# A change to a kernel

A Trainium2 kernel in raw Bass. Each change is traced through the code before it is run; then its result is given, and at the end why.

## The inputs

From the reference program:

~~~python
D_MODEL = 1024
BATCH = 1
SEQ = 256
DEPTH = 2
N_MIXERS = 2
N_RET_LAYERS = (DEPTH + 1) // 2
N_CONV_LAYERS = DEPTH // 2
RET_HEADS = D_MODEL // 256
RET_QK_DIM = D_MODEL // RET_HEADS
RET_V_DIM = 2 * D_MODEL // RET_HEADS
RET_CHUNK = 128
ROPE_BASE = 10000.0
CONV_WIDTH = 31
FF_DIM = 7 * D_MODEL // 2
N_EXPERTS = 8
TOP_K = 2
EPS = 1e-6
kernel_name = "hybrid_retention_conformer_moe"
_drawn_inputs = setup_inputs
def setup_inputs(seed: int = 0) -> dict:
    key = jax.random.key(seed)
    ks = jax.random.split(key, 20)
    f32 = jnp.float32
    D, F, E = D_MODEL, FF_DIM, N_EXPERTS
    ret_in = 2 * RET_HEADS * RET_QK_DIM + 2 * RET_HEADS * RET_V_DIM
    ret_v = RET_HEADS * RET_V_DIM
    def nrm(k, shape, fan_in):
        return jax.random.normal(k, shape, f32) * (fan_in ** -0.5)
    def gain(k, shape):
        return 1.0 + 0.02 * jax.random.normal(k, shape, f32)
    def bias(k, shape):
        return 0.02 * jax.random.normal(k, shape, f32)
    return {
        "x": jax.random.normal(ks[0], (BATCH, SEQ, D), f32),
        "positions": jnp.broadcast_to(jnp.arange(SEQ, dtype=jnp.int32)[None, :], (BATCH, SEQ)),
        "norm_mix_g": gain(ks[1], (DEPTH, D)),
        "norm_ffn_g": gain(ks[2], (DEPTH, D)),
        "final_norm_g": gain(ks[3], (D,)),
        "ret_w_in": nrm(ks[4], (N_RET_LAYERS, D, ret_in), D),
        "ret_w_out": nrm(ks[5], (N_RET_LAYERS, ret_v, D), ret_v),
        "conv_w_pw1": nrm(ks[6], (N_CONV_LAYERS, D, 2 * D), D),
        "conv_b_pw1": bias(ks[7], (N_CONV_LAYERS, 2 * D)),
        "conv_w_dw": nrm(ks[8], (N_CONV_LAYERS, CONV_WIDTH, D), CONV_WIDTH),
        "conv_b_dw": bias(ks[9], (N_CONV_LAYERS, D)),
        "conv_ln_g": gain(ks[10], (N_CONV_LAYERS, D)),
        "conv_ln_b": bias(ks[11], (N_CONV_LAYERS, D)),
        "conv_w_pw2": nrm(ks[12], (N_CONV_LAYERS, D, D), D),
        "conv_b_pw2": bias(ks[13], (N_CONV_LAYERS, D)),
        "ffn_w_gu": nrm(ks[14], (N_RET_LAYERS, D, 2 * F), D),
        "ffn_w_down": nrm(ks[15], (N_RET_LAYERS, F, D), F),
        "moe_w_router": nrm(ks[16], (N_CONV_LAYERS, D, E), D),
        "moe_w_gu": nrm(ks[17], (N_CONV_LAYERS, E, D, 2 * F), D),
        "moe_w_down": nrm(ks[18], (N_CONV_LAYERS, E, F, D), F),
    }
def setup_inputs(seed=0):
    import zlib
    import numpy as np
    out = dict(_drawn_inputs(seed))
    spreads = {}
    factors = {'final_norm_g': 9.07,
     'conv_b_pw1': 3.942,
     'conv_ln_g': 2.844,
     'conv_ln_b': 6.661,
     'conv_b_pw2': 4.827}
    for name, (base, spread) in spreads.items():
        noise = np.random.default_rng([zlib.crc32(name.encode()), seed]).standard_normal(out[name].shape)
        drawn = base * np.exp(spread * noise) if base else spread * noise
        out[name] = __import__('jax').numpy.asarray(drawn.astype(out[name].dtype))
    for name, factor in factors.items():
        out[name] = (out[name] * factor).astype(out[name].dtype)
    return out
~~~

## The kernel

This version passes the check below. Parts that the changes do not touch are left out, as marked.

~~~python
import numpy as np
import concourse.bass as bass
from concourse import mybir
from contextlib import ExitStack
SEQ, D, P = 256, 1024, 128
TILES = SEQ // P
HEADS, DQK, DV = 4, 256, 512
FF, NE = 3584, 8
TAPS = 31
EPS = 1e-6
BANK = 512
DC = D // P
RAW, SPLIT = 6, 3
# ... lines 14 to 20 left out
B_MOE = B_PW2 + 4
# ... lines 22 to 26 left out
HALF = P // 2
# ... lines 28 to 37 left out
def trunk(nc, x, positions, norm_mix_g, norm_ffn_g, final_norm_g, ret_w_in, ret_w_out, conv_w_pw1,
# ... lines 39 to 41 left out
    ALU, ACT, AX = mybir.AluOpType, mybir.ActivationFunctionType, mybir.AxisListType
    ctx = ExitStack()
    with ctx:
        ctx.enter_context(nc.allow_non_contiguous_dma(reason="small vectors"))
        cursor = [(nc.sbuf_base + 63) // 64 * 64]
        def at(name, shape, dt, where=None):
            size = int(np.prod(shape[1:])) * 4
            off = cursor[0] if where is None else where
            if where is None:
                cursor[0] += (size + 63) // 64 * 64
            assert off + size <= nc.sbuf_usable_end, (name, off + size)
            return nc.alloc_sbuf_tensor_at(name, shape, dt, offset=off)
# ... lines 54 to 56 left out
        res = at("res", [P, TILES, D], f32)
# ... lines 58 to 65 left out
        ident, earlier, ones, iota, fold, share = (mats[:, i, :] for i in range(6))
# ... lines 67 to 73 left out
        rstd = at("rstd", [P, 2], f32)
# ... lines 75 to 126 left out
        hT32 = at("hT32", [P, DC, SEQ], f32, conv_at + 16384)
        m_at = conv_at + 24576
        yh = at("yh", [P, 2, D], f32r, m_at)
        yl = at("yl", [P, 2, D], f32r, m_at + 8192)
        spare = [at("spare0", [P, BLK], f32, m_at), at("spare1", [P, BLK], f32, conv_at + 8192),
                 at("spare2", [P, BLK], f32, m_at + 8192), at("spare3", [P, BLK], f32, conv_at + 16384)]
        ring = raw + spare
        onehot = at("onehot", [P, TILES, 2 * P], f32r, m_at + 16384)
        onehotT = at("onehotT", [P, 2, SEQ], f32r, m_at + 18432)
        identr = at("identr", [P, P], f32r, m_at + 20480)
        wr = at("wr", [P, DC, NE], f32, m_at + 20992)
        route = at("route", [P, NE * NE + 2 * NE], f32, m_at + 26048)
        perm = at("perm", [P, NE, NE], f32, m_at + 20992)
# ... lines 140 to 146 stand in the diff
        comb = at("comb", [P, TILES, NE + 1], f32, m_at + 23232)
        plan = at("plan", [P, 3, NE + 1], i32, m_at + 23360)
        planf = at("planf", [P, 6, NE], f32, m_at + 23488)
        slot = at("slot", [P, NE, 2 * TILES, 2], f32, m_at + 23680)
        zeros = at("zeros", [P, BANK], f32r, m_at + 24000)
        z_rows = nc.dram_tensor("z_rows", (SEQ + 1, D), f32, kind="Internal").ap()
        table = nc.dram_tensor("slot_table", (2 * NE * P, 1), f32, kind="Internal").ap()
        by_slot = table.rearrange("(p n) o -> p (n o)", p=P)
        xg = at("xg", [P, 4, D], f32, conv_at)
        fill = at("fill", [P, 2 * NE], f32, m_at + 21248)
        token = at("token", [P, 3], f32, m_at + 21312)
        row_of = at("row_of", [P, NE, 2], i32, m_at + 21376)
        mark = at("mark", [P, TILES, NE], f32, m_at + 21632)
        twice = at("twice", [P, NE], f32, m_at + 21696)
        both = at("both", [P, TILES], f32, m_at + 21760)
        cell = at("cell", [P, 2, TILES], f32, m_at + 21824)
        second = at("second", [P, 2, TILES], f32, m_at + 21888)
        address = at("address", [P, 2, TILES], i32, m_at + 21952)
        doubled = at("doubled", [P, NE, 2], f32, m_at + 22016)
        low = at("low", [P, NE, 2], f32, m_at + 22080)
        folded = at("folded", [P, NE, 2], f32, m_at + 22144)
# ... lines 168 to 176 left out
        X = [xx[:, :, 0, :], xx[:, :, 1, :], xb0, xb1]
        bank = [ctx.enter_context(nc.psum_tensor(f"bank{i}", [P, BANK], f32)) for i in range(8)]
        def sem(name):
            return ctx.enter_context(nc.semaphore(name))
# ... lines 181 to 186 left out
        L = {n: sem(f"ld_{n}") for n in ("x0", "x1", "pos", "gain0", "gain1", "gain2", "gain3", "gain4", "mats", "ident",
# ... lines 188 to 190 left out
        rstd_done = sem("rstd_done")
# ... lines 192 to 195 left out
        zT_done = sem("zT_done")
# ... lines 197 to 215 left out
        res_done = sem("res_done")
# ... lines 217 to 247 left out
        hT32_done = sem("hT32_done")
        hT32b_done = sem("hT32b_done")
        lg_ps = sem("lg_ps")
        lg_max = sem("lg_max")
        ex_done = sem("ex_done")
        sel_done = sem("sel_done")
        rank_ps = sem("rank_ps")
        plan_done = sem("plan_done")
        moe_set = sem("moe_set")
# ... lines 257 to 260 left out
        onehot_done = sem("onehot_done")
# ... lines 262 to 275 left out
        rows2_in = sem("rows2_in")
        side_rows_in = sem("side_rows_in")
        gate1_out = sem("gate1_out")
# ... lines 279 to 286 stand in the diff
        order_done = sem("order_done")
        sorted_done = sem("sorted_done")
        side_onehot_done = sem("side_onehot_done")
# ... lines 290 to 307 left out
        dve_seq = sem("dve_seq")
# ... lines 309 to 313 left out
        DOWN = [[bank[4], bank[5]], [bank[6], bank[7]]]
# ... lines 315 to 321 left out
        SCAT_LAST = [bank[0], bank[2], bank[4], bank[5]]
# ... lines 323 to 334 left out
        def landings(block, six=0):
# ... lines 336 to 339 left out
            count = block // RAW + 1 + split_in_two
# ... lines 341 to 366 left out
        def _(sp):
            for t in range(TILES):
                sp.dma_start(res[:, t, :], x[0, t * P:(t + 1) * P, :]).then_inc(L[f"x{t}"], 16)
            def load(base, src, six=0):
# ... lines 371 to 373 left out
                if before >= 0:
                    sp.wait_ge(lo_done, before + 1 + 6 * six)
                elif place == RAW:
                    sp.wait_ge(lnb_ps, 1)
# ... lines 378 to 384 stand in the diff
                return w[half * 512:(half + 1) * 512, bass.ds(col, BANK)].rearrange("(c p) n -> p c n", p=P)
            def rows(w, row):
                return w[bass.ds(row, 256), :].rearrange("(c p) n -> p c n", p=P)
            for n in range(12):
                for half in range(2):
                    load(2 * n + half, cols(ret_w_in[0], half, n * BANK))
                if n == 0:
                    sp.dma_start(posi[:, :], positions[0].rearrange("(t p) -> p t", p=P)).then_inc(L["pos"], 16)
                    sp.dma_start(freq[:, :], c_freq.partition_broadcast(P)).then_inc(L["freq"], 16)
                    for i, w in enumerate((conv_b_dw, conv_ln_g, conv_ln_b)):
                        sp.dma_start(small[i * DC:(i + 1) * DC, :], w[0].rearrange("(c p) -> c p", p=P)).then_inc(L["small"], 16)
                    sp.dma_start(small[3 * DC:5 * DC, :], conv_b_pw1[0].rearrange("(c p) -> c p", p=P)).then_inc(L["small"], 16)
                    sp.dma_start(small[5 * DC:6 * DC, :], norm_ffn_g[1].rearrange("(c p) -> c p", p=P)).then_inc(L["small"], 16)
# ... lines 398 to 414 left out
            for b in range(8):
                q, half = b // 2, b % 2
                sp.wait_ge(lo_done, B_PW1 + b - RAW + 1)
# ... lines 418 to 478 left out
            for t in range(TILES):
                for h in range(2):
                    sp.wait_ge(z_done, 16 + 2 * t + h + 1)
                    cols = slice(h * BANK, (h + 1) * BANK)
                    sp.dma_start(out[0, t * P:(t + 1) * P, cols], z[:, t, cols]).then_inc(out_done, 16)
            sp.wait_ge(out_done, 64)
        @block.gpsimd
        def _(pool):
# ... lines 487 to 490 left out
            def root(k):
                for t in range(TILES):
                    pool.wait_ge(ms_done, 2 * k + t + 1)
                    nc.gpsimd.tensor_tensor(rstd[:, t:t + 1], ms[:, t:t + 1], mhalf[:, 0:1], ALU.pow).then_inc(rstd_done, 1)
# ... lines 495 to 503 left out
            for g in range(GROUPS):
                nc.gpsimd.memset(phases[g][:, 0:PAD // 2], 0.0).then_inc(pad_set, 1)
# ... lines 506 to 512 stand in the diff
            nc.gpsimd.memset(tot[:, 2:3], 0.0).then_inc(scat_ps, 2)
            nc.gpsimd.memset(plan[:, 0:2, 0:1], 0).then_inc(moe_set, 1)
# ... lines 515 to 517 left out
            def build_onehot(dst, place):
                for h in range(2):
                    for n in range(2 * TILES):
                        at_ = n % 2 * P + h * HALF
# ... lines 522 to 524 left out
            seq = [0]
            def own(ins):
                seq[0] += 1
                ins.then_inc(pool_seq, 1)
                pool.wait_ge(pool_seq, seq[0])
# ... lines 530 to 535 left out
            for k in range(2):
                for t in range(TILES):
                    nc.gpsimd.indirect_dma_start(out=table, out_offset=bass.IndirectOffsetOnAxis(ap=address[:, k, t:t + 1], axis=0),
                                                 in_=token[:, t:t + 1], in_offset=None).then_inc(table_done, 16)
# ... lines 540 to 557 left out
            def later_plan():
# ... lines 559 to 565 left out
                nc.gpsimd.tensor_copy(plan[:, 0, 2:NE + 1], planf[:, 0, 1:NE]).then_inc(order_done, 1)
# ... lines 567 to 571 left out
            for h in range(2):
                nc.gpsimd.dma_start(flat[1][h * HALF:(h + 1) * HALF, :], by_slot[0:HALF, :]).then_inc(table_read, 16)
# ... lines 574 to 583 left out
            for place in range(1, SIDE):
# ... lines 585 to 594 left out
                build_onehot(onehot, place).then_inc(onehot_done, 1)
# ... lines 596 to 602 left out
        def _(act):
            seq = [0]
            def own(ins):
                seq[0] += 1
                ins.then_inc(act_seq, 1)
                act.wait_ge(act_seq, seq[0])
            act.dma_start(mats[:, 0, :], c_mats[:, 0, :]).then_inc(L["ident"], 16)
            act.dma_start(gains[0:1, 0, :], norm_mix_g[0:1, :]).then_inc(L["gain0"], 16)
            act.dma_start(mats[:, 1:6, :], c_mats[:, 1:6, :]).then_inc(L["mats"], 16)
            def squares(k, tiles=range(TILES)):
                for t in tiles:
                    if k == 0:
# ... lines 615 to 621 stand in the diff
                base, six = absolute(base, six)
                place = home(base, six)
                act.wait_ge(landed_in[place], 16 * landings(base, six) + 16 * six)
                if base >= SPLIT:
                    act.wait_ge(whi_read, base - SPLIT + 1 + 6 * six)
                    act.wait_ge(lo_done, base - SPLIT + 1 + 6 * six)
                nc.scalar.activation(whi[base % SPLIT][:, :], ring[place][:, :], ACT.Copy).then_inc(hi_done, 1)
            def xh_evac(k, tiles=range(TILES)):
                for t in tiles:
                    for q in range(2):
                        act.wait_ge(zT_done, 4 * k + 2 * t + q + 1)
                        nc.scalar.activation(xh[:, 4 * q:4 * q + 4, t, :],
                                             bank[2 * t + q][:, :].rearrange("p (c n) -> p c n", c=4),
                                             ACT.Copy).then_inc(xh_done, 1)
# ... lines 636 to 650 left out
            for n in range(1, 12):
                hi(2 * n)
                hi(2 * n + 1)
                if n == 1:
                    act.wait_ge(small_ps, 1)
                    nc.scalar.activation(smallT[:, :], bank[4][:, 256:304], ACT.Copy).then_inc(small_sb, 1)
                    nc.scalar.activation(wdwT[:, :], bank[4][:, 0:248], ACT.Copy).then_inc(small_sb, 1)
# ... lines 658 to 665 left out
            for h in range(HEADS):
                act.wait_ge(qkT_done, 2 * h + 1)
                nc.scalar.activation(qT[:, 2 * h:2 * h + 2, :], bank[QKT[2 * h]][:, :].rearrange("p (c n) -> p c n", c=2),
                                     ACT.Copy).then_inc(qTc, 1)
# ... lines 670 to 675 left out
            def oTh_evac(h):
                for t in range(TILES):
                    act.wait_ge(oT_ps, 2 * h + t + 1)
                    nc.scalar.activation(oTh[:, 4 * h:4 * h + 4, t * P:(t + 1) * P],
                                         bank[6 + t][:, :].rearrange("p (c n) -> p c n", c=4), ACT.Copy).then_inc(oTh_done, 1)
# ... lines 681 to 825 left out
            for t in range(TILES):
                act.wait_ge(lnr_done, 1)
                nc.scalar.activation(diag[:, t, :], ident, ACT.Copy, scale=lnv[:, 1, t:t + 1]).then_inc(lnd_done, 1)
            for c in range(DC):
                act.wait_ge(yn_done, c + 1)
                own(nc.scalar.activation(y[:, c, :], y[:, c, :], ACT.Silu, bias=smallT[:, 2 * DC + c:2 * DC + c + 1],
                                         scale=smallT[:, DC + c:DC + c + 1]))
                nc.scalar.activation(xh[:, c, :, :], y[:, c, :].rearrange("p (t n) -> p t n", t=TILES), ACT.Copy).then_inc(vh_done, 1)
# ... lines 834 to 854 stand in the diff
            nc.scalar.activation(warm[:, 0:1], smallT[:, 0:1], ACT.Silu)
            act.wait_ge(zn_done, 2)
            for t in range(TILES):
                act.dma_start(z_rows[t * P:(t + 1) * P, :], z[:, t, :]).then_inc(z_stored, 16)
            def xh_gathered(e, banks=bank):
                for q in range(2):
                    act.wait_ge(gather_ps, 2 * e + q + 1)
                    nc.scalar.activation(xh[:, 4 * q:4 * q + 4, 0, :], banks[q][:, :].rearrange("p (c n) -> p c n", c=4),
                                         ACT.Copy).then_inc(xeh_done, 1)
# ... lines 864 to 869 left out
            def ohT_evac(e, tiles):
                act.wait_ge(ohT_ps, e + 1)
                nc.scalar.activation(onehotT[:, 0:tiles, :],
                                     bank[6][:, 0:tiles * SEQ].rearrange("p (s n) -> p s n", s=tiles),
                                     ACT.Copy).then_inc(ohT_done, 1)
            def y_hi(used):
                act.wait_ge(pe_done, used)
                for n in range(2):
                    nc.scalar.activation(yh[:, 0, n * BANK:(n + 1) * BANK], DOWN[0][n][:, :], ACT.Copy).then_inc(yh_done, 1)
# ... lines 879 to 988 left out
            def turned(s, kind):
                if kind == FEW:
# ... lines 991 to 993 left out
                    nc.scalar.activation(up_sum, halves_of(bank[2])[0], ACT.Copy).then_inc(hid_done, 1)
# ... lines 995 to 1035 left out
            def side_y_hi():
                act.wait_ge(side_done, 1)
                act.wait_ge(tile1_free, 2 * MAINS)
                for n in range(2):
                    nc.scalar.activation(yh[:, 0, n * BANK:(n + 1) * BANK], SIDE_DOWN[0][n][:, :], ACT.Copy).then_inc(yh_done, 1)
                nc.scalar.activation(yh[:, 1, :], acc[:, :], ACT.Copy).then_inc(side_yh_done, 1)
# ... lines 1042 to 1048 left out
                    plain_step(s + 4 + j, kind, six + j)
                hidden_hi(s + STEPS, kind)
            def main_onehotT_out(i):
# ... lines 1052 to 1057 stand in the diff
                if part == 0:
                    few_front(e)
                for i in steps_of(part):
# ... lines 1061 to 1158 left out
        def _(dve):
            seq = [0]
            def own(ins):
                seq[0] += 1
                ins.then_inc(dve_seq, 1)
                dve.wait_ge(dve_seq, seq[0])
# ... lines 1165 to 1174 left out
            def normalise(k, t, halves=(0, 1)):
                dve.wait_ge(L[f"gain{k}"], 16)
                dve.wait_ge(rstd_done, 2 * k + t + 1)
                for h in halves:
                    cols = slice(h * BANK, (h + 1) * BANK)
# ... lines 1180 to 1195 left out
            def normalise_first(t):
                dve.wait_ge(gain_ps, 1)
                dve.wait_ge(rstd_done, t + 1)
                for h in range(2):
                    cols = slice(h * BANK, (h + 1) * BANK)
# ... lines 1201 to 1268 left out
            def head(h):
# ... lines 1270 to 1278 left out
                for t in range(TILES):
                    m = 2 * h + t
                    nc.vector.scalar_tensor_tensor(o[:, h, t, :], bank[OB[h] + t][:, :], mv[:, m, 0:1], sg[:, h, t, :],
                                                   ALU.subtract, ALU.mult).then_inc(o_free, 1)
            def oTl_evac(h):
                for t in range(TILES):
                    dve.wait_ge(oTh_done, 2 * h + t + 1)
                    nc.vector.tensor_tensor(oTl[:, 4 * h:4 * h + 4, t * P:(t + 1) * P],
                                            bank[6 + t][:, :].rearrange("p (c n) -> p c n", c=4),
                                            oTh[:, 4 * h:4 * h + 4, t * P:(t + 1) * P].bitcast(f32),
                                            ALU.subtract).then_inc(oTl_done, 1)
# ... lines 1290 to 1308 left out
            def residual(n, used, banks=DOWN):
                for t in range(TILES):
# ... lines 1311 to 1314 left out
                    for h in range(2):
                        cols = slice(h * BANK, (h + 1) * BANK)
                        last = nc.vector.tensor_tensor(res[:, t, cols], banks[t][h][:, :], res[:, t, cols], ALU.add)
                    last.then_inc(res_done, 1)
# ... lines 1319 to 1323 left out
            def add_banks(t, banks):
                for h in range(2):
                    cols = slice(h * BANK, (h + 1) * BANK)
                    last = nc.vector.tensor_tensor(res[:, t, cols], banks[t][h][:, :], res[:, t, cols], ALU.add)
# ... lines 1328 to 1334 stand in the diff
            lo(B_FFN)
            dve.wait_ge(half_down, 1)
            add_banks(0, DOWN_R)
            times_gain(1, 0)
            dve.wait_ge(pe_done, B_FFN)
            add_banks(1, DOWN_R)
            times_gain(1, 1)
# ... lines 1342 to 1371 left out
            def vl(c):
                dve.wait_ge(vh_done, c + 1)
                nc.vector.tensor_tensor(xl[:, c, :, :], y[:, c, :].rearrange("p (t n) -> p t n", t=TILES),
                                        xh[:, c, :, :].bitcast(f32), ALU.subtract).then_inc(vl_done, 1)
# ... lines 1376 to 1433 left out
            count = [0]
# ... lines 1435 to 1481 left out
            dve.wait_ge(L["wr"], 16)
# ... lines 1483 to 1485 left out
            for c in range(DC):
                nc.vector.tensor_tensor(y[:, c, :], y[:, c, :], bank[0][:, 0:SEQ], ALU.subtract).then_inc(yc_done, 1)
# ... lines 1488 to 1502 left out
            for t in range(TILES):
                last = nc.vector.tensor_tensor(res[:, t, :], res[:, t, :], bias2[:, :], ALU.add)
# ... lines 1505 to 1578 stand in the diff
                for q in range(2):
                    dve.wait_ge(xeh_done, 2 * e + q + 1)
# ... lines 1581 to 1586 stand in the diff
            more = w64[:, 0, 0, :].rearrange("p (a b) -> p a b", a=NE)
            tied = w64[:, 0, 1, :].rearrange("p (a b) -> p a b", a=NE)
            nc.vector.tensor_tensor(more, of_f, of_e, ALU.is_gt)
            own(nc.vector.tensor_tensor(tied, of_f, of_e, ALU.is_equal))
            own(nc.vector.tensor_tensor(tied, tied, before, ALU.mult))
            own(nc.vector.tensor_tensor(more, more, tied, ALU.add))
            own(nc.vector.reduce_sum(planf[:, 5, :], more, AX.X))
            own(nc.vector.tensor_tensor(perm[:, :, :], planf[:, 5, :].unsqueeze(1).to_broadcast([P, NE, NE]),
# ... lines 1595 to 1618 left out
            def y_lo(e):
                for n in range(2):
                    dve.wait_ge(yh_done, 2 * e + n + 1)
                    cols = slice(n * BANK, (n + 1) * BANK)
                    nc.vector.tensor_tensor(yl[:, 0, cols], DOWN[0][n][:, :], yh[:, 0, cols].bitcast(f32),
                                            ALU.subtract).then_inc(yl_done, 1)
            def y_lo2(n2):
                dve.wait_ge(y2h_done, n2 + 1)
                for n in range(2):
                    cols = slice(n * BANK, (n + 1) * BANK)
                    last = nc.vector.tensor_tensor(yl[:, 1, cols], DOWN[1][n][:, :], yh[:, 1, cols].bitcast(f32), ALU.subtract)
                last.then_inc(y2l_done, 1)
            def accumulate(e, banks=SCAT, share_at=None, halves=(0, 1)):
                for n in halves:
                    dve.wait_ge(scat_ps, 2 * e + n + 1)
                    for t in range(TILES):
                        cols = slice(n * BANK, (n + 1) * BANK)
# ... lines 1636 to 1639 left out
                        if n == 1:
                            last.then_inc(res_done, 1)
# ... lines 1642 to 1742 left out
            def side_sum(n):
                dve.wait_ge(acc_set, 1)
                dve.wait_ge(tile1_done, n)
                for h in range(2):
                    cols = slice(h * BANK, (h + 1) * BANK)
# ... lines 1748 to 1794 left out
            def side_y_lo():
                for n in range(2):
                    dve.wait_ge(yh_done, 2 * SIDE + n + 1)
                    cols = slice(n * BANK, (n + 1) * BANK)
                    nc.vector.tensor_tensor(yl[:, 0, cols], SIDE_DOWN[0][n][:, :], yh[:, 0, cols].bitcast(f32),
                                            ALU.subtract).then_inc(yl_done, 1)
                dve.wait_ge(side_yh_done, 1)
                nc.vector.tensor_tensor(yl[:, 1, :], acc[:, :], yh[:, 1, :].bitcast(f32), ALU.subtract).then_inc(side_yl_done, 1)
# ... lines 1803 to 1809 left out
                plain_step(s + 5, kind, six + 1)
                plain_step(s + 6, kind, six + 2, True)
            def row_addresses():
# ... lines 1813 to 1820 stand in the diff
                own(nc.vector.scalar_tensor_tensor(mark[:, :, :], ranks, 2.0 * NE, mark[:, :, :], ALU.mult, ALU.add))
                nc.vector.reduce_max(cell[:, 0, :], mark[:, :, :], AX.X)
                own(nc.vector.reduce_sum(both[:, :], mark[:, :, :], AX.X))
                own(nc.vector.tensor_tensor(cell[:, 1, :], both[:, :], cell[:, 0, :], ALU.subtract))
                own(nc.vector.tensor_scalar(second[:, :, :], cell[:, :, :], 2.0 * NE * (P + 1) + 0.5, 1.0 - 2.0 * NE * P,
                                            ALU.is_gt, ALU.mult))
                for t in range(TILES):
                    nc.vector.tensor_scalar(token[:, t:t + 1], token[:, 2:3], -1.0, P * (t + 1) - 1.0, ALU.mult, ALU.add)
# ... lines 1829 to 1931 left out
            for n in range(2):
                dve.wait_ge(yh_done, 2 * NE + n + 1)
                cols = slice(n * BANK, (n + 1) * BANK)
# ... lines 1935 to 1938 left out
            for t in range(TILES):
                dve.wait_ge(scat_ps, 2 * NE + t + 1)
                for n in range(2):
                    cols = slice(n * BANK, (n + 1) * BANK)
# ... lines 1943 to 1947 left out
        def _(pe):
# ... lines 1949 to 2312 left out
            for r in range(4):
# ... lines 2314 to 2326 left out
                for t in range(TILES):
                    for c in range(2):
                        for n in range(2):
                            last = nc.tensor.matmul(DOWN[t][n][:, :], xh[:, 2 * r + c, t, :],
                                                    wlo[base % SPLIT][:, c * D + n * BANK:c * D + (n + 1) * BANK],
                                                    start=False, stop=r == 3 and c == 1)
                    if r == 3 and t == 0:
# ... lines 2334 to 2368 stand in the diff
                    for t in range(TILES):
                        last = nc.tensor.matmul(dst, z[:, t, c * P:(c + 1) * P],
                                                onehot[:, t, tile * P:(tile + 1) * P].bitcast(f32),
# ... lines 2372 to 2382 left out
            def side_gather():
                pe.wait_ge(side_rows_in, 32)
                for c in range(DC):
                    for t in range(TILES):
                        at_ = c % 2 * SEQ + t * P
# ... lines 2388 to 2395 left out
            def scatter(e, tiles, banks=SCAT, back=onehotT, halves=(0, 1)):
                for n in halves:
                    cols = slice(n * BANK, (n + 1) * BANK)
# ... lines 2399 to 2429 left out
            def expert(e, need):
                six, done = STEPS * e, STEPS * e + STEPS
                pe.wait_ge(onehot_done, e + 1)
# ... lines 2433 to 2448 left out
                pe.wait_ge(res_done, 2 * e + 8)
# ... lines 2450 to 2479 left out
            pe.wait_ge(zn_done, TILES)
            pe.wait_ge(onehot0_done, 1)
# ... lines 2482 to 2488 stand in the diff
                expert(e, need)
            def plain_turn(dst, src):
                for c in range(4):
                    last = nc.tensor.transpose(dst[:, c * P:(c + 1) * P], src[:, c * P:(c + 1) * P], ident)
# ... lines 2493 to 2666 left out
            for t in range(TILES):
                for n in range(2):
                    dst, cols = SCAT_LAST[2 * t + n][:, :], slice(n * BANK, (n + 1) * BANK)
# ... lines 2670 to 2673 left out
def constants():
# ... lines 2675 to 2685 left out
    lg = np.log1p(-(2.0 ** (-5.0 - np.arange(HEADS, dtype=np.float64))))
# ... lines 2687 to 2695 left out
    route = np.concatenate([(e[None, :] < e[:, None]).reshape(-1), first, rank_at]).astype(f)
# ... lines 2697 to 2713 left out
~~~

## The check

Each version is built for the chip and then run in the instruction-level simulator with its race detector on. The run must end, and the outputs must be finite and agree with the reference within bounds. A version can fail by a data race, a semaphore race, a deadlock, NaN or inf, wrong values, a read of memory that it has not written, or a refusal by the build. The simulator fills memory that was never written with NaN and refuses most reads of bytes that still belong to an earlier tile. The race detector takes semaphore waits and drains, with what follows from them, as order. Queue order serves between TensorE's matmuls and transposes, except in the row-tile case below; on another engine it does not order a compute instruction's write after an earlier compute instruction's read, whatever the distance. It also counts as data races, when nothing orders them, two engines on one PSUM bank and 32-partition quadrant, reads included; two matmuls from different row tiles of one tiling mode into one bank and quadrant; and two Pool instructions in which different Q7 cores both read or both write the same 16 partitions, the cores being counted from each operand's start partition. A wait on an engine's compute instruction covers its earlier compute instructions. Most reads of SBUF or PSUM bytes last written under another tensor's name are refused, padding included.

## Change 1, to the kernel above

~~~diff
--- before.py
+++ after.py
@@ -140,7 +140,6 @@
         sorted4 = at("sorted4", [P, 4, NE], f32, m_at + 21504)
         lg = at("lg", [P, TILES, NE], f32, m_at + 21504)
         srt = at("srt", [P, TILES, 8], f32, m_at + 21568)
-        lgT = at("lgT", [NE, SEQ], f32, m_at + 21632)
         w64 = at("w64", [P, 2, TILES, 64], f32, m_at + 21632)
         rk = at("rk", [P, 8, TILES, NE], f32, m_at + 22656)
         tot = at("tot", [P, 4], f32, m_at + 23168)
@@ -279,8 +278,8 @@
         gate1_ps = sem("gate1_ps")
         onehot0_done = sem("onehot0_done")
         wr_done = sem("wr_done")
-        lgT_ps = sem("lgT_ps")
-        lgT_done = sem("lgT_done")
+        res_half = sem("res_half")
+        lg_sb = sem("lg_sb")
         tile1_done = sem("tile1_done")
         acc_set = sem("acc_set")
         side_done = sem("side_done")
@@ -378,7 +377,7 @@
                 elif place == RAW + 2:
                     sp.wait_ge(lo_done, B_MOE + 1)
                 elif place == RAW + 3:
-                    sp.wait_ge(lgT_ps, TILES)
+                    sp.wait_ge(lg_ps, TILES)
                 dst = ring[place][:, :].rearrange("p (c n) -> p c n", c=src.shape[1])
                 sp.dma_start(dst, src).then_inc(landed_in[place], 16)
             def cols(w, half, col):
@@ -506,7 +505,6 @@
             nc.gpsimd.memset(zeros[:, :].bitcast(f32), 0.0).then_inc(moe_set, 1)
             nc.gpsimd.memset(onehotT[:, :, :].bitcast(f32), 0.0).then_inc(moe_set, 1)
             nc.gpsimd.memset(comb[:, :, 0:1], 0.0).then_inc(moe_set, 1)
-            nc.gpsimd.memset(rk[:, 5, 0, :], 0.0).then_inc(moe_set, 1)
             nc.gpsimd.memset(fill[:, :], float(SEQ)).then_inc(fill_set, 1)
             nc.gpsimd.memset(tot[:, 0:1], 0.0).then_inc(yh_done, 2)
             nc.gpsimd.memset(tot[:, 1:2], 0.0).then_inc(yl_done, 2)
@@ -615,7 +613,10 @@
                         act.wait_ge(L[f"x{t}"], 16)
                         act.wait_ge(mhalf_set, 2)
                     else:
-                        act.wait_ge(res_done, 2 * (k - 1 if k < 4 else k - 1 + NE) + t + 1)
+                        if k == 3:
+                            act.wait_ge(res_half, 2 * t + 2)
+                        else:
+                            act.wait_ge(res_done, 2 * (k - 1 if k < 4 else k - 1 + NE) + t + 1)
                     dst = unread[:, t, :] if k == 1 else unread3[:, t, :] if k == 3 else z[:, t, :]
                     nc.scalar.activation(dst, res[:, t, :], ACT.Square, accum_out=ss[:, t:t + 1]).then_inc(ss_done, 1)
             def hi(base, six=0):
@@ -834,21 +835,18 @@
             hi(B_PW2 + 3)
             hi(B_MOE)
             hi(B_MOE + 1)
-            for t in range(TILES):
-                if t == 0:
-                    squares(3, (0,))
-                act.wait_ge(zT_done, 12 + 2 * t + 1)
-                nc.scalar.activation(hT32[:, 0:4, t * P:(t + 1) * P],
-                                     bank[2 * t][:, :].rearrange("p (c n) -> p c n", c=4), ACT.Copy).then_inc(hT32_done, 1)
-            squares(3, (1,))
-            for t in range(TILES):
-                act.wait_ge(lgT_ps, t + 1)
-                nc.scalar.activation(lgT[:, t * P:(t + 1) * P], bank[4 + t][0:NE, 0:P], ACT.Copy).then_inc(lgT_done, 1)
+            def hT32_evac(t, q):
+                act.wait_ge(zT_done, 12 + 2 * t + q + 1)
+                nc.scalar.activation(hT32[:, 4 * q:4 * q + 4, t * P:(t + 1) * P],
+                                     bank[2 * t + q][:, :].rearrange("p (c n) -> p c n", c=4), ACT.Copy).then_inc(hT32_done, 1)
+            hT32_evac(0, 0)
+            hT32_evac(0, 1)
+            hT32_evac(1, 1)
+            squares(3)
             for t in range(TILES):
                 act.wait_ge(z_done, 12 + 2 * t + 2)
                 act.wait_ge(rstd_done, 6 + t + 1)
                 nc.scalar.activation(z[:, t, :], z[:, t, :], ACT.Copy, scale=rstd[:, t:t + 1]).then_inc(zn_done, 1)
-            hi(B_MOE + 2)
             nc.scalar.activation(identr[:, :], ident, ACT.Copy).then_inc(identr_done, 1)
             act.wait_ge(lg_max, 1)
             nc.scalar.activation(rk[:, 0, :, :], rk[:, 7, :, :], ACT.Exp).then_inc(ex_done, 1)
@@ -1052,6 +1050,7 @@
                 act.wait_ge(ohT_ps, i + SOLO + 1)
                 nc.scalar.activation(onehotT[:, 0, :], bank[3][:, 0:SEQ], ACT.Copy).then_inc(ohT_done, 1)
             xh_gathered(0)
+            hi(B_MOE + 2)
             act.wait_ge(plan_done, 1)
             hi(B_MOE + 3)
             def part_few(e, part):
@@ -1328,7 +1327,10 @@
                 last.then_inc(res_done, 1)
             def times_gain(k, t):
                 dve.wait_ge(L[f"gain{k}"], 16)
-                dve.wait_ge(res_done, 2 * k - 1 + t)
+                if k == 3:
+                    dve.wait_ge(res_half, 2 * t + 2)
+                else:
+                    dve.wait_ge(res_done, 2 * k - 1 + t)
                 for h in range(2):
                     cols = slice(h * BANK, (h + 1) * BANK)
                     nc.vector.tensor_tensor(z[:, t, cols], res[:, t, cols], gains[:, k % 2, cols], ALU.mult).then_inc(z_done, 1)
@@ -1505,74 +1507,74 @@
             own(last)
             lo(B_MOE)
             lo(B_MOE + 1)
+            def add_halves(t):
+                for h in range(2):
+                    cols = slice(h * BANK, (h + 1) * BANK)
+                    last = nc.vector.tensor_tensor(res[:, t, cols], DOWN[t][h][:, :], res[:, t, cols], ALU.add)
+                    last.then_inc(res_half, 1)
             dve.wait_ge(half_down, 3)
-            add_banks(0, DOWN)
+            add_halves(0)
             dve.wait_ge(pe_done, B_MOE)
-            add_banks(1, DOWN)
+            add_halves(1)
+            dve.wait_ge(zT_done, 15)
+            nc.vector.tensor_copy(hT32[:, 0:4, P:SEQ],
+                                  bank[2][:, :].rearrange("p (c n) -> p c n", c=4)).then_inc(hT32b_done, 1)
+            times_gain(3, 0)
             mean_square(3, 0)
-            for t in range(TILES):
-                dve.wait_ge(zT_done, 12 + 2 * t + 2)
-                nc.vector.tensor_copy(hT32[:, 4:8, t * P:(t + 1) * P],
-                                      bank[2 * t + 1][:, :].rearrange("p (c n) -> p c n", c=4)).then_inc(hT32b_done, 1)
-            times_gain(3, 0)
+            times_gain(3, 1)
             mean_square(3, 1)
-            times_gain(3, 1)
+            nc.vector.tensor_scalar(twice[:, :], iota[:, 0:NE], 2.0, 1.0, ALU.mult, ALU.add)
+            nc.vector.reduce_sum(token[:, 2:3], earlier, AX.X)
             dve.wait_ge(L["route"], 16)
-            dve.wait_ge(lg_ps, 1)
-            for t in range(TILES):
-                dve.wait_ge(rstd_done, 6 + t + 1)
-                last = nc.vector.tensor_scalar(lg[:, t, :], bank[6][:, t * NE:(t + 1) * NE], rstd[:, t:t + 1], None, ALU.mult)
-            own(last)
+            dve.wait_ge(lg_ps, TILES)
+            own(nc.vector.tensor_copy(lg[:, :, :], bank[6][:, 0:TILES * NE].rearrange("p (t e) -> p t e", t=TILES)))
             before = route[:, 0:64].rearrange("p (a b) -> p a b", a=NE)
-            for t in range(TILES):
-                le = lg[:, t, :].unsqueeze(2).to_broadcast([P, NE, NE])
-                lf = lg[:, t, :].unsqueeze(1).to_broadcast([P, NE, NE])
-                nc.vector.tensor_tensor(w64[:, 0, t, :].rearrange("p (a b) -> p a b", a=NE), lf, le, ALU.is_gt)
-                last = nc.vector.tensor_tensor(w64[:, 1, t, :].rearrange("p (a b) -> p a b", a=NE), lf, le, ALU.is_equal)
-            own(last)
-            own(nc.vector.tensor_tensor(w64[:, 1, :, :], w64[:, 1, :, :],
+            pairs = [w64[:, i, :, :].rearrange("p t (a b) -> p t a b", a=NE) for i in range(2)]
+            own(nc.vector.tensor_tensor(pairs[0], lg[:, :, :].unsqueeze(2).to_broadcast([P, TILES, NE, NE]),
+                                        lg[:, :, :].unsqueeze(3).to_broadcast([P, TILES, NE, NE]), ALU.is_ge))
+            own(nc.vector.tensor_tensor(w64[:, 1, :, :], w64[:, 0, :, :],
                                         route[:, 0:64].unsqueeze(1).to_broadcast([P, TILES, 64]), ALU.mult))
-            own(nc.vector.tensor_tensor(w64[:, 0, :, :], w64[:, 0, :, :], w64[:, 1, :, :], ALU.add))
-            own(nc.vector.reduce_sum(rk[:, 1, :, :], w64[:, 0, :, :].rearrange("p t (a b) -> p t a b", a=NE), AX.X))
-            own(nc.vector.tensor_scalar(rk[:, 4, :, :], rk[:, 1, :, :], 1.5, None, ALU.is_lt))
-            nc.vector.tensor_copy(rk[:, 6, 0, :], rk[:, 4, 0, :])
-            nc.vector.tensor_tensor(rk[:, 6, 1, :], rk[:, 4, 0, :], rk[:, 4, 1, :], ALU.add).then_inc(sel_done, 1)
+            own(nc.vector.tensor_tensor(pairs[0], pairs[1], pairs[1].rearrange("p t a b -> p t b a"), ALU.subtract))
+            own(nc.vector.reduce_sum(rk[:, 1, :, :], pairs[0], AX.X))
+            nc.vector.scalar_tensor_tensor(rk[:, 4, :, :], rk[:, 1, :, :], NE - 2.5,
+                                           iota[:, 0:NE].unsqueeze(1).to_broadcast([P, TILES, NE]),
+                                           ALU.add, ALU.is_lt).then_inc(sel_done, 1)
             for t in range(TILES):
                 own(nc.vector.max(srt[:, t, :], lg[:, t, :]))
-                last = nc.vector.tensor_scalar(rk[:, 7, t, :], lg[:, t, :], srt[:, t, 0:1], None, ALU.subtract)
+                dve.wait_ge(rstd_done, 6 + t + 1)
+                last = nc.vector.tensor_scalar(rk[:, 7, t, :], lg[:, t, :], srt[:, t, 0:1], rstd[:, t:t + 1],
+                                               ALU.subtract, ALU.mult)
             last.then_inc(lg_max, 1)
             dve.wait_ge(rank_ps, 1)
+            dve.wait_ge(sel_done, 1)
             pref = bank[5][:, 0:TILES * NE].rearrange("p (t e) -> p t e", t=TILES)
             own(nc.vector.scalar_tensor_tensor(rk[:, 5, :, :], pref, 1.0, rk[:, 4, :, :], ALU.add, ALU.mult))
+            def first_rows(tile, h, places, base):
+                for t in range(TILES):
+                    at_ = tile * P + h * HALF
+                    last = nc.vector.tensor_scalar(onehot[:, t, at_:at_ + HALF], iota[:, base:base + HALF],
+                                                   places[:, t:t + 1], None, ALU.is_equal)
+                return last
+            first_place = rk[:, 5, :, 0]
+            folded_place = slot[:, 0, 0:2 * TILES:2, 1]
+            dve.wait_ge(rank_ps, 2)
+            nc.vector.tensor_scalar(planf[:, 3, 0:1], bank[4][:, 0:1], HALF + 0.5, -float(HALF), ALU.is_gt,
+                                    ALU.mult).then_inc(dve_seq, 1)
+            seq[0] += 1
+            first_rows(0, 0, first_place, 1)
+            dve.wait_ge(dve_seq, seq[0])
+            own(nc.vector.tensor_scalar(folded_place, first_place, planf[:, 3, 0:1], None, ALU.add))
+            first_rows(0, 1, folded_place, 1).then_inc(onehot0_done, 1)
+            dve.wait_ge(moe_set, 4)
             for i in range(3):
-                last = nc.vector.tensor_scalar(planf[:, i, :], bank[5][:, 2 * NE:3 * NE], (i + 1) * HALF + 0.5, None, ALU.is_gt)
+                last = nc.vector.tensor_scalar(planf[:, i, 0:1], bank[4][:, 0:1], (i + 1) * HALF + 0.5, None,
+                                               ALU.is_gt)
             own(last)
-            nc.vector.tensor_scalar(planf[:, 3, :], planf[:, 0, :], -float(HALF), HALF - 1.0, ALU.mult,
-                                    ALU.add).then_inc(res_done, 2)
-            last = nc.vector.tensor_tensor(planf[:, 4, :], planf[:, 1, :], planf[:, 2, :], ALU.subtract)
-            own(last)
-            own(nc.vector.tensor_scalar(planf[:, 4, :], planf[:, 4, :], float(HALF), -1.0 - P, ALU.mult, ALU.add))
-            dve.wait_ge(moe_set, 5)
-            for t in range(TILES):
-                place = rk[:, 5, t, :]
-                nc.vector.tensor_scalar(slot[:, 0:NE, 2 * t, 0], place, -1.0, None, ALU.add)
-                nc.vector.tensor_tensor(slot[:, 0:NE, 2 * t, 1], place, planf[:, 3, :], ALU.add)
-                nc.vector.tensor_scalar(slot[:, 0:NE, 2 * t + 1, 0], place, -1.0 - P, None, ALU.add)
-                last = nc.vector.tensor_tensor(slot[:, 0:NE, 2 * t + 1, 1], place, planf[:, 4, :], ALU.add)
-            own(last)
-            def first_onehot(tile):
-                for h in range(2):
-                    for t in range(TILES):
-                        at_ = tile * P + h * HALF
-                        last = nc.vector.tensor_scalar(onehot[:, t, at_:at_ + HALF], iota[:, h * HALF:(h + 1) * HALF],
-                                                       slot[:, 0, 2 * t + tile, h:h + 1], None, ALU.is_equal)
-                return last
-            first_onehot(0).then_inc(onehot0_done, 1)
-            first_onehot(1).then_inc(onehot_done, 1)
-            count = bank[5][:, 2 * NE:3 * NE]
+            count = bank[4][:, 0:NE]
             nc.vector.tensor_copy(rk[:, 6, 0, :], count)
-            nc.vector.tensor_copy(rk[:, 6, 1, :], iota[:, 0:NE])
-            own(nc.vector.tensor_tensor(planf[:, 5, :], count, route[:, 64:64 + NE], ALU.add))
+            nc.vector.tensor_copy(rk[:, 6, 1, :], iota[:, 0:NE]).then_inc(res_done, 4)
+            own(nc.vector.tensor_tensor(planf[:, 4, 0:1], planf[:, 1, 0:1], planf[:, 2, 0:1], ALU.subtract))
+            nc.vector.tensor_tensor(planf[:, 5, :], count, route[:, 64:64 + NE], ALU.add)
             own(nc.vector.tensor_tensor(planf[:, 0, 0:1], planf[:, 0, 0:1], planf[:, 1, 0:1], ALU.add))
             nc.vector.tensor_tensor(plan[:, 0, 1:2], planf[:, 0, 0:1], planf[:, 2, 0:1], ALU.add).then_inc(plan_done, 1)
             def xl_gathered(e, banks=bank):
@@ -1581,6 +1583,12 @@
                     nc.vector.tensor_tensor(xl[:, 4 * q:4 * q + 4, 0, :], banks[q][:, :].rearrange("p (c n) -> p c n", c=4),
                                                    xh[:, 4 * q:4 * q + 4, 0, :].bitcast(f32), ALU.subtract).then_inc(xel_done, 1)
             xl_gathered(0)
+            second_place = slot[:, 0, 1:2 * TILES:2, :]
+            own(nc.vector.tensor_scalar(planf[:, 4, 0:1], planf[:, 4, 0:1], float(HALF), -1.0 - P, ALU.mult, ALU.add))
+            nc.vector.tensor_scalar(second_place[:, :, 0], first_place, -1.0 - P, None, ALU.add)
+            own(nc.vector.tensor_scalar(second_place[:, :, 1], first_place, planf[:, 4, 0:1], None, ALU.add))
+            first_rows(1, 0, second_place[:, :, 0], 0)
+            first_rows(1, 1, second_place[:, :, 1], HALF).then_inc(onehot_done, 1)
             lo(B_MOE + 2)
             of_e = planf[:, 5, :].unsqueeze(2).to_broadcast([P, NE, NE])
             of_f = planf[:, 5, :].unsqueeze(1).to_broadcast([P, NE, NE])
@@ -1813,8 +1821,6 @@
                 ranks = sorted4[:, 0:TILES, :]
                 nc.vector.tensor_scalar(doubled[:, :, 0], sorted4[:, 2, :], HALF + 0.5, None, ALU.is_lt)
                 nc.vector.tensor_scalar(doubled[:, :, 1], sorted4[:, 2, :], P + HALF + 0.5, None, ALU.is_lt)
-                nc.vector.tensor_scalar(twice[:, :], iota[:, 0:NE], 2.0, 1.0, ALU.mult, ALU.add)
-                nc.vector.reduce_sum(token[:, 2:3], earlier, AX.X)
                 own(nc.vector.tensor_scalar(mark[:, :, :], ranks, 0.5, None, ALU.is_gt))
                 own(nc.vector.tensor_tensor(mark[:, :, :], mark[:, :, :],
                                             twice[:, :].unsqueeze(1).to_broadcast([P, TILES, NE]), ALU.mult))
@@ -2334,35 +2340,39 @@
                         last.then_inc(half_down, 1)
                 last.then_inc(pe_done, 1)
             for t in range(TILES):
-                pe.wait_ge(res_done, 5 + t)
                 for c in range(DC):
+                    if c % 4 == 0:
+                        pe.wait_ge(res_half, 2 * t + c // 4 + 1)
                     last = nc.tensor.transpose(bank[2 * t + c // 4][:, c % 4 * P:(c % 4 + 1) * P],
                                                res[:, t, c * P:(c + 1) * P], ident)
                     if c % 4 == 3:
                         last.then_inc(zT_done, 1)
             pe.wait_ge(wr_done, 1)
             for t in range(TILES):
-                pe.wait_ge(hT32_done, t + 1)
-                pe.wait_ge(hT32b_done, t + 1)
                 for c in range(DC):
-                    last = nc.tensor.matmul(bank[4 + t][0:NE, 0:P], wr[:, c, :], hT32[:, c, t * P:(t + 1) * P],
+                    if c % 4 == 0:
+                        if t == 0:
+                            pe.wait_ge(hT32_done, c // 4 + 1)
+                        elif c == 0:
+                            pe.wait_ge(hT32b_done, 1)
+                        else:
+                            pe.wait_ge(hT32_done, 3)
+                    last = nc.tensor.matmul(bank[6][:, t * NE:(t + 1) * NE], hT32[:, c, t * P:(t + 1) * P], wr[:, c, :],
                                             start=c == 0, stop=c == DC - 1)
-                last.then_inc(lgT_ps, 1)
-            for t in range(TILES):
-                pe.wait_ge(lgT_done, t + 1)
-                last = nc.tensor.transpose(bank[6][:, t * NE:(t + 1) * NE], lgT[:, t * P:(t + 1) * P], ident[0:NE, 0:NE])
-            last.then_inc(lg_ps, 1)
+                last.then_inc(lg_ps, 1)
             def keep_busy(products):
                 for _ in range(products):
                     nc.tensor.matmul(bank[7][:, :], zeros[:, 0:P], zeros[:, :], start=True, stop=True)
-            pe.wait_ge(moe_set, 5)
+            pe.wait_ge(moe_set, 4)
             keep_busy(6)
             pe.wait_ge(sel_done, 1)
-            nc.tensor.matmul(bank[5][:, 0:3 * NE], earlier,
-                             rk[:, 4:6, :, :].rearrange("p i t e -> p (i t e)")[:, 0:3 * NE], start=True, stop=False)
-            nc.tensor.matmul(bank[5][:, NE:3 * NE], ones, rk[:, 6, :, :].rearrange("p t e -> p (t e)"),
-                             start=False, stop=True).then_inc(rank_ps, 1)
-            keep_busy(4)
+            nc.tensor.matmul(bank[5][:, 0:2 * NE], earlier, rk[:, 4, :, :].rearrange("p t e -> p (t e)"),
+                             start=True, stop=False)
+            nc.tensor.matmul(bank[5][:, NE:2 * NE], ones, rk[:, 4, 0, :], start=False, stop=True).then_inc(rank_ps, 1)
+            for t in range(TILES):
+                last = nc.tensor.matmul(bank[4][:, 0:NE], ones, rk[:, 4, t, :], start=t == 0, stop=t == TILES - 1)
+            last.then_inc(rank_ps, 1)
+            keep_busy(3)
             def gather(tile, halfway=None):
                 for c in range(DC):
                     dst = bank[2 * tile + c // 4][:, c % 4 * P:(c % 4 + 1) * P]
@@ -2482,7 +2492,7 @@
             gather(0, gather_ps).then_inc(gather_ps, 1)
             pe.wait_ge(identr_done, 1)
             pe.wait_ge(plan_done, 1)
-            pe.wait_ge(moe_set, 5)
+            pe.wait_ge(moe_set, 4)
             with pe.Fori(0, SOLO) as e:
                 need = need_of(pe, e)
                 opening_gates(e, need)
~~~

### Trace

1. The hunks in order.
 - `lgT` is removed.
 - `lgT_ps` and `lgT_done` give way to `res_half` and `lg_sb`.
 - SP's load into spare 3 waits on `lg_ps` for TILES.
 - Pool loses the memset of `rk[:, 5, 0, :]`, one `moe_set` increment.
 - ACT's `squares(3)` waits on `res_half`. The hT32 copies are split per bank, with three on ACT. `hi(B_MOE + 2)` moves after `xh_gathered(0)`.
 - DVE `times_gain(3)` waits on `res_half`.
 - The DVE routing block is rewritten: `add_halves`, `lg`, `w64`, `rk`, `planf`, `slot`, `onehot`, with `twice` and `token[:, 2:3]` moved early. `row_addresses` loses those two writes.
 - PE router products go directly to bank 6, ranks to bank 5, counts to bank 4. `moe_set` waits become 4.

2. `res_half`: `add_halves(0)` brings it to 1 and 2, and `add_halves(1)` to 3 and 4. PE transposes wait for `2*t + c//4 + 1`: t=0 gives 1 and 2, t=1 gives 3 and 4, each matching the half read. `squares(3)` and `times_gain(3, t)` wait for 2 and 4. These agree.

3. `res_done`: the old version waited for 5 and 6 after the two adds, so it stood at 4 before. It then rose by 1, 1 and 2 to reach 8. Now `then_inc(res_done, 4)` takes it from 4 to 8. `pe.wait_ge(res_done, 2 * e + 8)` for e=0 asks for 8, and e=6 asks for 20. The totals are preserved.

4. hT32 copies: the transposes give `zT_done` 13 to 16. ACT takes 13 (bank 0), 14 (bank 1) and 16 (bank 3), while DVE takes 15 (bank 2). Each bank has one reader. PE waits for `hT32_done` 1 and 2 for t=0, then `hT32b_done` 1 and `hT32_done` 3 for t=1, which cover c 0..3 and 4..7. Could DVE stall? It waits for 15 after both `add_halves`, and those are all that PE needs, so no cycle forms.

5. Router product: `hT32[:, c, ...]` stationary [128,128] and `wr` moving [128,8] give [128 tokens, 8] in bank 6. Bank 6 is DOWN[1][0]. Its last read is in `add_halves(1)`, and PE has waited for `res_half` 4 before this point. The t=1 group opens after the t=0 group is finished. The Trainium skill, on PSUM, says that such an opening clears bits and not data, so columns 0..7 remain. DVE reads after `lg_ps` reaches 2. Spare 3 (conv_at+16384, hT32's bytes) is loaded only after the same count, after the last product.

6. Selection arithmetic: `pairs[0][a,b] = l_b >= l_a`. Multiplying by b<a gives w1. The sum S of w1[a,b] − w1[b,a] relates to the true rank by rank = S + 7 − a. Rank < 1.5 means S + 5.5 < a, and NE − 2.5 = 5.5 against `iota` holds the same test, ties included. The scale `rstd` is positive, so unscaled logits rank the same, and `rk[:, 7]` still multiplies by it. The waits through `own` separate each writer and reader, and `sel_done` is waited before `rk[:, 4]` is read on DVE.

7. Counts and places: bank 5 has ranks, with `ones` times tile 0 added to columns 8..15. Bank 4 has the sum over both tiles. DVE reads bank 5 after `rank_ps` 1, while PE moves to bank 4, then 7. Could `planf[:, 5, :]` read bank 4 after `res_done` has risen and PE has reused the bank? PE also waits for `plan_done` before its loop, and that increment is on a later DVE instruction. The gather uses banks 0 and 1. That is ordered.
 Values: place 1 gives column 0 (iota base 1). The upper half has place − 64 when the count passes 64, otherwise place itself, equal to the old `place + 63` against iota 64... Place 129 in the second tile gives 0. The formulas agree.

8. `moe_set`: one memset less, 5 to 4, and the waits are changed alike. `rk[:, 5, 0]` was needed for the old 3*NE product, which is gone. `slot` for experts 1 to 7 is no longer written here; left-out lines decide their filling.

9. Moved writes: `nc.vector.tensor_scalar(twice[:, :], iota[:, 0:NE], 2.0, 1.0, ALU.mult, ALU.add)` now stands before `dve.wait_ge(L["route"], 16)`. Do its bytes survive until `row_addresses`? `twice` is at m_at+21696, 32 bytes, to 21728. `w64` is [P, 2, 2, 64] fp32 at m_at+21632: 1024 bytes, to 22656. So `twice` lies inside `w64`, at bytes 64 to 96 of `w64[:, 0, 0, :]`, elements 16 to 23.

10. What follows the write: `own(...)` on `lg` waits for DVE, so the write is ordered and there is no race. Then `pairs[0]` is written, covering all of `w64[:, 0]`, elements 16 to 23 of t=0 included. `pairs[0]` is written again by the subtraction, and later `more = w64[:, 0, 0, :]` is written a third time. Each puts `w64` data over `twice`.

11. The reader: `row_addresses` multiplies `mark` by `twice[:, :].unsqueeze(1)`. Its own write of `twice` was removed, and the printed body has no other. The old code wrote `twice` there, after the printed writes of `w64`. Now the bytes were last written under the name `w64`, in the printed lines by the is_gt/add results of `more`. The check refuses such a read. If it were let through, the 0/1/2 values would give wrong slot addresses.

12. `token[:, 2:3]` is at m_at+21320 to 21324. `wr` and `perm` end at 21248, `fill` at 21312, `row_of` starts at 21376, and `lg` starts at 21504. Nothing printed covers it, so that move is harmless.

13. ACT and scratch: `squares(3)` no longer precedes `lg_ps`, so could its scratch clash with `lg` or `w64`? `mean_square(3, t)` lines are left out; by role they take the sums from ACT before DVE goes on. `hi(B_MOE + 2)` waits only for DVE's and PE's earlier work, and its `lo` follows `xl_gathered(0)`, so no cycle appears.

14. Ranking: the only fault found is certain on every schedule, namely `twice` overwritten by `w64` before its read in `row_addresses`. Semaphore counts, banks and arithmetic before it close. The forecast is a refused read of bytes that belong to another tensor, met when `row_addresses` runs.

Verdict before the run: it reads memory that it has not written, or goes out of bounds (chance of passing: 4 in 100).

### Result

The version read memory that it had not written, or went out of bounds.

~~~text
RuntimeError: Attempt to read data for sbuf tensor twice_148 (id: 105) accessed memory that's potentially conflicting with
  - w64_135 (line 53, 
~~~

## Trying a fix

Steps 9 to 11 found this fault. The message's `twice_148` is the tensor at `m_at + 21696`, and `w64_135` is the one at `m_at + 21632` covering it. `twice` must be filled after the last `w64` write, and `row_addresses` is the place already ordered so.

~~~diff
--- before.py
+++ after.py
@@ -1524,5 +1524,4 @@
             times_gain(3, 1)
             mean_square(3, 1)
-            nc.vector.tensor_scalar(twice[:, :], iota[:, 0:NE], 2.0, 1.0, ALU.mult, ALU.add)
             nc.vector.reduce_sum(token[:, 2:3], earlier, AX.X)
             dve.wait_ge(L["route"], 16)
@@ -1822,4 +1821,5 @@
                 nc.vector.tensor_scalar(doubled[:, :, 0], sorted4[:, 2, :], HALF + 0.5, None, ALU.is_lt)
                 nc.vector.tensor_scalar(doubled[:, :, 1], sorted4[:, 2, :], P + HALF + 0.5, None, ALU.is_lt)
+                nc.vector.tensor_scalar(twice[:, :], iota[:, 0:NE], 2.0, 1.0, ALU.mult, ALU.add)
                 own(nc.vector.tensor_scalar(mark[:, :, :], ranks, 0.5, None, ALU.is_gt))
                 own(nc.vector.tensor_tensor(mark[:, :, :], mark[:, :, :],
~~~

The restored write gives `twice` its own bytes after `more` and `tied`, and the following `own` on `mark` covers it before the multiply. No semaphore count or address moves. `token[:, 2:3]` stays early, at bytes no printed tensor covers. The remaining risk is a second fault behind the first: left-out lines may overlap `token`, or read `slot` or `planf` columns that the shorter routing block no longer fills. That leaves a pass likely but not sure. Chance of passing: 77 in 100.

The patched version passed the check.

The pass confirms that `twice` was the only fault the check met, and shows no second one behind it. It settles nothing about a chip. The patch cures the fault but gives up the early `twice` write; the `token[:, 2:3]` write stays early. "must be filled after the last `w64` write" is too strong: bytes clear of `w64` would also serve. Nor has `twice` "its own bytes": they remain shared, and only the order of writes changed. That `row_addresses` is "already ordered so" rested on left-out lines, since its call is not printed; for the check, the pass shows only that no `w64` write comes between the fill and the read.

## Why change 1 failed

The deciding rule is the check's: most reads of SBUF or PSUM bytes last written under another tensor's name are refused, as this one was. Before the change, `row_addresses` wrote `twice` itself, the `own` on `mark` ordered that write before the multiply, and no `w64` write came between the two. A chip would be harmed too (not run): by the printed lines the bytes of `twice` hold 0 or 1 in place of each 2e + 1, and a further `w64` write in left-out lines 1595 to 1618 could put other values there but would not restore `twice`. The marks and the slot addresses would be wrong.

The trace in hindsight. The forecast before the first run was right, by the right cause. Steps 9 to 11 decided it. Step 11 is false in "the 0/1/2 values": `is_gt` and the masked `is_equal` exclude each other, so `more` ends as 0 or 1. Step 13 is false in "waits only for DVE's and PE's earlier work": `hi` also has `act.wait_ge(landed_in[place], ...)`, SP's load. Step 8's filling of `slot` and step 13's `mean_square` rested on left-out lines. The patched version keeps all the other changes, the early `token[:, 2:3]` write included, so its pass settles those doubts for the check.

To carry over. When a write to a hand-placed SBUF buffer is moved earlier, compute its byte range and compare it with every scratch tensor written between the new place and the first read.
